# A change to a kernel

A Trainium2 kernel in raw Bass. Each change is traced through the code before it is run; then its result is given, and at the end why.

## The inputs

From the reference program:

~~~python
D_MODEL = 1024
BATCH = 1
SEQ = 1024
DEPTH = 2
N_A = max(1, DEPTH // 2)
N_B = DEPTH - N_A
D_RNN = 1280
RNN_BLOCKS = 10
RNN_BW = D_RNN // RNN_BLOCKS
CONV_WIDTH = 4
LRU_C = 8.0
N_HEADS = 8
QK_NOPE = 128
QK_ROPE = 64
V_DIM = 128
KV_RANK = 256
Q_RANK = 384
ROPE_THETA = 10000.0
Q_BLOCK = 128
ATTN_SCALE = (QK_NOPE + QK_ROPE) ** -0.5
EPS = 1e-6
DA_HEADS = 8
DA_HEAD_DIM = 64
DA_WIDTH = DA_HEADS * 2 * DA_HEAD_DIM
SSD_WIDTH = D_MODEL
SSD_HEAD_DIM = 64
SSD_HEADS = SSD_WIDTH // SSD_HEAD_DIM
SSD_GROUPS = 2
SSD_STATE = 128
SSD_CONV = 4
SSD_CHUNK = 128
SSD_CONV_DIM = SSD_WIDTH + 2 * SSD_GROUPS * SSD_STATE
SW_HEADS = 16
SW_KV_HEADS = 2
SW_GQ = SW_HEADS // SW_KV_HEADS
SW_HEAD_DIM = 64
SW_WIDTH = SW_HEADS * SW_HEAD_DIM
SW_KV_WIDTH = SW_KV_HEADS * SW_HEAD_DIM
WINDOW = 128
EPS_2 = 1e-5
N_EVEN = (DEPTH + 1) // 2
N_ODD = DEPTH // 2
EVEN_IN = 4 * DA_WIDTH + SSD_WIDTH + SSD_CONV_DIM + SSD_HEADS
ODD_IN = 2 * SW_WIDTH + 2 * SW_KV_WIDTH
def setup_inputs(seed=0):
    out = dict(first_inputs(seed))
    for name, value in second_inputs(seed + 1).items():
        if name != "x":
            out[name + "_2"] = value
    return out
def setup_inputs(seed=0):
    import zlib
    import numpy as np
    out = dict(_drawn_inputs(seed))
    spreads = {}
    factors = {'norm_a': 4.263,
     'b_rg': 8.0,
     'b_ig': 8.0,
     'norm_kv': 8.0,
     'kv_norm': 8.0,
     'norm_b': 8.0,
     'q_norm': 8.0,
     'norm_a_2': 2.871,
     'conv_b_a_2': 3.682,
     'ssd_norm_a_2': 4.879,
     'lambda_q1_a_2': 4.699,
     'lambda_k1_a_2': 8.0,
     'subln_a_2': 8.0,
     'norm_c_2': 8.0,
     'b_in_c_2': 5.678,
     'final_norm_2': 22.661,
     'd_skip_a_2': 7.371,
     'sinks_c_2': 36.39}
    for name, (base, spread) in spreads.items():
        noise = np.random.default_rng([zlib.crc32(name.encode()), seed]).standard_normal(out[name].shape)
        drawn = base * np.exp(spread * noise) if base else spread * noise
        out[name] = __import__('jax').numpy.asarray(drawn.astype(out[name].dtype))
    for name, factor in factors.items():
        out[name] = (out[name] * factor).astype(out[name].dtype)
    return out
~~~

## The kernel

This version passes the check below. Parts that the changes do not touch are left out, as marked.

~~~python
from contextlib import ExitStack
import numpy as np
import concourse.bass as bass
from concourse import mybir
from concourse.alu_op_type import AluOpType as ALU
F32 = mybir.dt.float32
F32R = mybir.dt.float32r
ACT = mybir.ActivationFunctionType
AX = mybir.AxisListType
P = 128
S = 1024
HALF = 512
D = 1024
DT = D // P
QT = S // P
QG = 2 * P
RNN_TILES = 10
MLA_HEADS, Q_KT, KV_KT = 8, 3, 2
MLA_SCALE = 192.0 ** -0.5
DA_HEADS = 8
DA_SCALE = 64.0 ** -0.5
# ... lines 22 to 26 left out
BIG = 1e30
# ... lines 28 to 34 left out
VEC, _at = {}, 0
for _n, _w in VEC_LAYOUT:
    VEC[_n] = _at
    _at += _w
VECS = _at
# ... lines 40 to 46 left out
class Core:
# ... lines 48 to 51 left out
    def sem(self, name):
        return self.ctx.enter_context(self.nc.semaphore(name))
    def sems(self, prefix, names):
        s = {n: self.nc.alloc_semaphore(name=f"{prefix}_{n}") for n in names.split()}
        self.stage_sems += s.values()
        return s
# ... lines 58 to 63 left out
        self.sp = self.pe = self.act = self.dve = self.pool = None
    def sync(self, program):
        self.sp = program
# ... lines 67 to 97 left out
class Link:
    def __init__(self, eng, sem, per=0, b=0):
        self.eng, self.sem, self.base, self.n = eng, sem, per * b, 0
    def __call__(self, ins):
        self.n += 1
        ins.then_inc(self.sem, 1)
        self.eng.wait_ge(self.sem, self.base + self.n)
def bank(ap, n):
    return ap[:, n * HALF:(n + 1) * HALF]
def as_f32(ap):
    return ap.bitcast(F32)
class Tile:
    def __init__(self, j0, h, per, i):
        self.slot = (j0 + h) % 2
        self.before = (j0 + h) // 2 + (per // 2) * i
        self.first = isinstance(self.before, int) and self.before == 0
def load_ahead(sp, k, j0, h, per, i, further=0, shift=None):
    t = Tile(j0, h + 2, per, i)
    sp.wait_ge(k.w_lo[t.slot], t.before)
    sp.dma_start(k.w_raw[:, t.slot, :],
                 k.stream[bass.ds((k.shift if shift is None else shift) + j0 + 2 + h + per * i + further, 1)].rearrange("a p c -> (a p) c")
                 ).then_inc(k.w_loaded[t.slot], 16)
def split_hi(act, k, t, width=DT * P):
    act.wait_ge(k.w_loaded[t.slot], t.before * 16 + 16)
    if not t.first:
        act.wait_ge(k.tile_done[t.slot], t.before)
    act.activation(k.w_hi_sb[:, t.slot, 0:width], k.w_raw[:, t.slot, 0:width],
                   ACT.Copy).then_inc(k.w_hi[t.slot], 1)
def split_lo(dve, k, t, width=DT * P):
    dve.wait_ge(k.w_hi[t.slot], t.before + 1)
    dve.tensor_tensor(k.w_lo_sb[:, t.slot, 0:width], k.w_raw[:, t.slot, 0:width],
                      as_f32(k.w_hi_sb[:, t.slot, 0:width]), ALU.subtract).then_inc(k.w_lo[t.slot], 1)
def three_passes(pe, out, w_hi, w_lo, x_hi, x_lo, first, last):
    pe.matmul(out, w_hi, x_hi, start=first, stop=False)
    pe.matmul(out, w_hi, x_lo, start=False, stop=False)
    return pe.matmul(out, w_lo, x_hi, start=False, stop=last)
def wait_tile(pe, k, t):
    pe.wait_ge(k.w_lo[t.slot], t.before + 1)
    if not t.first:
        pe.wait_ge(k.acc_free[t.slot], t.before)
def multiply_part(pe, k, t, acc, kt, kts, wk0=0, x0=0):
    w = slice((wk0 + kt) * P, (wk0 + kt + 1) * P)
    for n in range(2):
        mm = three_passes(pe, bank(acc, n), k.w_hi_sb[:, t.slot, w], k.w_lo_sb[:, t.slot, w],
                          bank(k.xh[:, x0 + kt, :], n), bank(k.xl[:, x0 + kt, :], n), kt == 0, kt == kts - 1)
    return mm
def multiply(pe, k, t, acc, kts, wk0=0, x0=0, operand=None):
    for kt in range(kts):
        if operand is not None:
            pe.wait_ge(operand[0], operand[1] + kt + 1)
        mm = multiply_part(pe, k, t, acc, kt, kts, wk0, x0)
    return mm
STATS = "ss v sd chain diag rb"
def stats_pe_sum(pe, k, s, b, ss, inv, squares_sum=None):
# ... lines 152 to 154 left out
    for t in range(QT):
        mm = pe.matmul(ss[:, t:t + 1], sq[:, t * P:(t + 1) * P], k.inv_col[:, inv:inv + 1],
                       start=True, stop=True)
    mm.then_inc(s["ss"], 1)
def stats_pe_spread(pe, k, s, b, rb):
    pe.wait_ge(s["diag"], b * QT + QT)
    for n in range(2):
        mm = pe.matmul(bank(rb, n), k.ones[:, :], bank(k.stat_diag, n), start=True, stop=True)
    mm.then_inc(s["rb"], 1)
# ... lines 164 to 166 left out
def stats_dve(dve, k, s, b, ss, eps):
    v, sd, r, u = (k.stat[:, n, :] for n in range(4))
    dve.wait_ge(s["ss"], b + 1)
    dve.tensor_scalar(v, ss[:, 0:QT], eps, None, ALU.add).then_inc(s["v"], 1)
    link = Link(dve, s["chain"], 5, b)
    dve.wait_ge(s["sd"], b + 1)
    link(dve.reciprocal(r, sd))
    link(dve.tensor_tensor(u, r, r, ALU.mult))
    link(dve.tensor_tensor(u, u, v, ALU.mult))
    link(dve.tensor_scalar(u, u, -0.5, 1.5, ALU.mult, ALU.add))
    link(dve.tensor_tensor(r, r, u, ALU.mult))
    for t in range(QT):
        dve.tensor_scalar(k.stat_diag[:, t * P:(t + 1) * P], k.ident[:, :], r[:, t:t + 1], None,
# ... lines 180 to 257 stand in the diff
    return slice(h * HALF, (h + 1) * HALF)
def newton(link, dve, v, sd, r, u):
    link(dve.reciprocal(r, sd))
    link(dve.tensor_tensor(u, r, r, ALU.mult))
    link(dve.tensor_tensor(u, u, v, ALU.mult))
    link(dve.tensor_scalar(u, u, -0.5, 1.5, ALU.mult, ALU.add))
    link(dve.tensor_tensor(r, r, u, ALU.mult))
def scale_weights(dve, k, t, gain, done):
    dve.wait_ge(k.w_loaded[t.slot], t.before * 16 + 16)
    w = k.w_raw[:, t.slot, :].rearrange("p (a c) -> p a c", c=P)
    g = k.vec[:, VEC[gain]:VEC[gain] + DT].unsqueeze(2).to_broadcast([P, DT, P])
    dve.tensor_tensor(w, w, g, ALU.mult).then_inc(done, 1)
class Begun:
    def __init__(self, k, prefix, y0, raw, totals):
        self.k, self.y0, self.raw, self.totals = k, y0, raw, totals
        self.j0, self.split = k.tile, 0
        self.s = k.sems(prefix, " ".join(f"in{n}" for n in range(len(raw))) + " hi lo")
    def tile(self, q):
        return Tile(self.j0, q, 2, 0)
    def load(self, sp, d):
        n = len(self.raw)
        if d >= n:
            sp.wait_ge(self.s["lo"], d - n + 1)
        sp.dma_start(self.raw[d % n], self.k.y_dram[self.y0 + d][:, half(0)]).then_inc(self.s[f"in{d % n}"], 16)
    def high(self, act, d, y=None):
        k, n = self.k, len(self.raw)
        if y is None:
            act.wait_ge(self.s[f"in{d % n}"], 16 * (d // n) + 16)
            y = self.raw[d % n]
        act.activation(k.xh[:, d, half(0)], y, ACT.Copy).then_inc(self.s["hi"], 1)
    def low(self, dve, d, y=None):
        k, n = self.k, len(self.raw)
        if y is None:
            y = self.raw[d % n]
        dve.wait_ge(self.s["hi"], d + 1)
        dve.tensor_tensor(k.xl[:, d, half(0)], y, as_f32(k.xh[:, d, half(0)]), ALU.subtract).then_inc(self.s["lo"], 1)
    def part(self, pe, d):
        k = self.k
        w = slice(d * P, (d + 1) * P)
        pe.wait_ge(self.s["lo"], d + 1)
        for q in range(2):
            t = self.tile(q)
            if d == 0:
                wait_tile(pe, k, t)
            mm = three_passes(pe, self.totals[q], k.w_hi_sb[:, t.slot, w], k.w_lo_sb[:, t.slot, w],
                              k.xh[:, d, half(0)], k.xl[:, d, half(0)], d == 0, d == DT - 1)
            if d == DT - 1:
                mm.then_inc(k.tile_done[t.slot], 1)
def project_halves(k, c, prefix, y0, kts, after, out=None, gain=None, begun=None, own=None):
# ... lines 307 to 310 left out
    tiles = 2 * DT
# ... lines 312 to 314 left out
    ahead = 2 if after != "end" else 0
    double = after == "a2"
    eps = EPS1 if after == "latent" else EPS2
    s = k.sems(prefix, "in0 in1 in2 in3 in4 in5 in6 in7 in8 piece0 piece1 piece_hi piece_lo hi lo one one2 sum sum2 ss v sd "
                       "chain diag rb gg scaled nhi nlo ws stored" + (" quarter late" if after == "end" else ""))
    def sb(name, shape, dt=F32):
        return c.enter_context(nc.sbuf_tensor(prefix + "_" + name, shape, dt))
# ... lines 322 to 334 left out
        x2h, x2l = (sb(n, [P, extra, S], F32R) for n in ("hi", "lo"))
# ... lines 336 to 340 left out
    def load_rest(sp):
        for q in (2, 3):
            t = tile(q)
            sp.wait_ge(k.w_lo[t.slot], t.before)
            sp.dma_start(k.w_raw[:, t.slot, :], k.stream[row(q)]).then_inc(k.w_loaded[t.slot], 16)
        for n in range(n_raw):
            sp.wait_ge(begun.s["lo"], max(d for d in range(kts - 1) if d % n_raw == n) + 1)
# ... lines 348 to 359 left out
    high = [k.xh[:, d, :] for d in range(DT)] + [x2h[:, d, :] for d in range(extra)]
    low = [k.xl[:, d, :] for d in range(DT)] + [x2l[:, d, :] for d in range(extra)]
# ... lines 362 to 380 left out
    def resid(q):
# ... lines 382 to 387 left out
    def load_piece(sp, q):
        if q >= 2:
            sp.wait_ge(s["piece_lo"], q - 1)
        sp.dma_start(w2[:, q % 2, :], k.stream[row(q) + 1][:, 0:extra * P]).then_inc(s[f"piece{q % 2}"], 16)
    def load_weights(sp, q):
        t = tile(q)
        sp.wait_ge(k.w_lo[t.slot], t.before)
        sp.dma_start(k.w_raw[:, t.slot, :], k.stream[row(q)]).then_inc(k.w_loaded[t.slot], 16)
        if extra and q < tiles:
            load_piece(sp, q)
    def piece_high(act, q):
        act.wait_ge(s[f"piece{q % 2}"], 16 * (q // 2) + 16)
        act.activation(w2h[:, q % 2, :], w2[:, q % 2, :], ACT.Copy).then_inc(s["piece_hi"], 1)
# ... lines 401 to 410 left out
    def operand_high(act, q):
# ... lines 412 to 414 left out
        if gain is None:
            act.activation(high[d][:, half(h)], y, ACT.Copy).then_inc(s["hi"], 1)
        else:
            act.activation(high[d][:, half(h)], y, ACT.Identity,
                           scale=k.vec[:, VEC[gain] + d:VEC[gain] + d + 1]).then_inc(s["hi"], 1)
    def operand_low(dve, q):
        h, d = divmod(q, kts)
        y = source(q)[0]
        dve.wait_ge(s["hi"], q - q0 + 1)
        if gain is None:
            dve.tensor_tensor(low[d][:, half(h)], y, as_f32(high[d][:, half(h)]), ALU.subtract).then_inc(s["lo"], 1)
        else:
            dve.scalar_tensor_tensor(out=low[d][:, half(h)], in0=y, scalar=k.vec[:, VEC[gain] + d:VEC[gain] + d + 1],
                                     in1=as_f32(high[d][:, half(h)]), op0=ALU.mult, op1=ALU.subtract
                                     ).then_inc(s["lo"], 1)
    def load_y(sp, q):
        h, d = divmod(q, kts)
        n = q - q0
        if n >= n_raw:
            sp.wait_ge(s["lo"], n - n_raw + 1)
# ... lines 435 to 439 left out
        ahead_.high, ahead_.low = operand_high, operand_low
    @block.sync
    def _(sp):
# ... lines 443 to 461 left out
        if after == "end":
            for d in range(DT):
                sp.wait_ge(s["scaled"], d + 1)
                sp.dma_start(out[d][:, half(0)], k.resid[:, d, half(0)]).then_inc(s["stored"], 16)
# ... lines 466 to 472 left out
    def _(pe):
        def part(q, kt):
            t = tile(q)
            if kt < DT:
                w = slice(kt * P, (kt + 1) * P)
                w_hi, w_lo = k.w_hi_sb[:, t.slot, w], k.w_lo_sb[:, t.slot, w]
            else:
                w = slice((kt - DT) * P, (kt - DT + 1) * P)
                w_hi, w_lo = w2h[:, q % 2, w], w2l[:, q % 2, w]
            x = half(q // DT)
            return three_passes(pe, total(q), w_hi, w_lo, high[kt][:, x], low[kt][:, x], kt == 0, kt == kts - 1)
# ... lines 484 to 504 left out
                pe.wait_ge(s["sum"], tiles)
# ... lines 506 to 515 left out
        def spread(h):
            pe.wait_ge(s["diag"], (2 if double else 1) * HS * (h + 1))
            if double:
                pe.matmul(factors(h, 0), k.ones[:, :], sum2[:, half(h)], start=True, stop=True)
            pe.matmul(factors(h), k.ones[:, :], k.stat_diag[:, half(h)], start=True, stop=True
                      ).then_inc(s["rb"], 1)
# ... lines 522 to 527 left out
        if begun is None:
# ... lines 529 to 536 left out
            rest = kts - (2 if done else 4)
# ... lines 538 to 604 left out
    def _(act):
# ... lines 606 to 625 left out
        for q in range(tiles - end):
# ... lines 627 to 642 left out
            if double:
                if q >= ring:
                    act.wait_ge(s["sum2"], q - ring + 2)
                act.activation(sq2[:, q % ring, :], resid(q), ACT.Square,
                               scale=k.vec[:, VEC["final1"] + q % DT:VEC["final1"] + q % DT + 1]
# ... lines 648 to 689 left out
            pool.tensor_tensor(k.stat_sq[:, at], k.stat_sq[:, at], sq[:, q % ring, :], ALU.add).then_inc(s["sum"], 1)
# ... lines 691 to 694 left out
        pool.wait_ge(s["sum"], tiles)
# ... lines 696 to 698 left out
    def _(dve):
# ... lines 700 to 747 left out
        def norm(h, ds):
            if ds[0] == 0:
                dve.wait_ge(s["rb"], h + 1)
# ... lines 751 to 774 left out
        def quarter_variance(c):
            dve.wait_ge(s["ss"], c + 2)
# ... lines 777 to 786 left out
        def finish():
# ... lines 788 to 796 left out
            dve.wait_ge(s["rb"], 2)
# ... lines 798 to 804 left out
            dve.wait_ge(s["rb"], 3)
            for d in range(DT):
                quarter_scaled(1, d)
        for q in range(tiles - end):
# ... lines 809 to 812 left out
            if q and q + 2 < tiles + ahead:
                dve.tensor_tensor(resid(q), total(q), resid(q), ALU.add).then_inc(k.acc_free[t.slot], 1)
# ... lines 815 to 818 left out
            if not q or q + 2 >= tiles + ahead:
                dve.tensor_tensor(resid(q), total(q), resid(q), ALU.add).then_inc(k.acc_free[t.slot], 1)
# ... lines 821 to 839 left out
def softplus_front(link, dve, x, neg, mag):
    link(dve.tensor_scalar(neg, x, -1.0, None, ALU.mult))
    return dve.tensor_tensor(mag, x, neg, ALU.max)
# ... lines 843 to 849 left out
        link(dve.scalar_tensor_tensor(out=p, in0=p, scalar=c, in1=w, op0=ALU.add, op1=ALU.mult))
    link(dve.scalar_tensor_tensor(out=p, in0=p, scalar=1.0, in1=u, op0=ALU.add, op1=ALU.mult))
    link(dve.tensor_scalar(p, p, 2.0, None, ALU.mult))
    link(dve.scalar_tensor_tensor(out=out, in0=x, scalar=0.0, in1=p, op0=ALU.max, op1=ALU.add))
class Ahead:
    count = 6
    def __init__(self, k, c):
        def sb(name, shape, dt=F32):
            return c.enter_context(k.nc.sbuf_tensor("out_a_" + name, shape, dt))
# ... lines 859 to 862 left out
def rglru(k, d, const, rows, ahead, factor):
# ... lines 864 to 867 left out
    s = k.sems("rnn", "u0 row triu half r_in0 r_in1 rg_done edge conv taps sg tg thr thi a t a2 v root bi bt "
                      "scan scan0 y y0 bt0 stored dlink mag e lam_sum lam g_front")
    def sb(name, cols=S, dt=F32):
        return d.enter_context(nc.sbuf_tensor("rnn_" + name, [P, cols], dt))
# ... lines 872 to 877 left out
    ahead.last = (y, s["y0"], 1)
    r_w = d.enter_context(nc.sbuf_tensor("rnn_r", [P, 2, 2 * P], F32))
    dw = d.enter_context(nc.sbuf_tensor("rnn_decay", [P, 7, RNN_TILES], F32))
# ... lines 881 to 893 left out
    def _(sp):
        def load_x(b):
            t = x_tile(b)
            sp.wait_ge(k.w_lo[t.slot], t.before)
            sp.dma_start(k.w_raw[:, t.slot, :], k.stream[3 * b]).then_inc(k.w_loaded[t.slot], 16)
        def load_g(b):
            t = g_tile(b)
            sp.wait_ge(k.w_lo[t.slot], t.before)
            sp.dma_start(k.w_raw[:, t.slot, :], k.stream[3 * b + (1 if b <= last else 2)]).then_inc(k.w_loaded[t.slot], 16)
        def load_gates(b):
            if b >= 2:
                sp.wait_ge(s["rg_done"], b - 1)
            sp.dma_start(r_w[:, b % 2, :], k.stream[3 * b + 2][:, 0:2 * P]).then_inc(s[f"r_in{b % 2}"], 16)
# ... lines 907 to 913 left out
        for b in range(RNN_TILES):
# ... lines 915 to 925 left out
            if b == last:
                for q in (2, 3):
                    ahead.load_weights(sp, q)
                for q in range(RNN_TILES, 16):
                    ahead.load_y(sp, q)
            sp.wait_ge(s["y"], b + 1)
            sp.dma_start(k.y_dram[b], y[:, :]).then_inc(s["stored"], 16)
        sp.wait_ge(s["triu"], 16)
        sp.wait_ge(s["stored"], 16 * RNN_TILES)
    @block.tensor
    def _(pe):
        for b in range(RNN_TILES):
# ... lines 938 to 944 stand in the diff
            for n in range(2):
                for g in range(2):
                    w = slice(g * P, g * P + P)
                    mm = pe.matmul(bank(gates[g], n), r_w[:, b % 2, w], bank(conv_x(b), n), start=True, stop=True)
            mm.then_inc(s["rg_done"], 1)
            if b < last:
                g = g_tile(b + 1)
                wait_tile(pe, k, g)
                for kt in range(DT):
                    mm = multiply_part(pe, k, g, k.acc[:, g.slot, :], kt, DT)
# ... lines 955 to 960 stand in the diff
            x = x_tile(b)
            if b:
                act.wait_ge(k.acc_free[x.slot], x.before + 1)
            else:
                act.wait_ge(s["u0"], 1)
            if b >= 2:
                act.wait_ge(s["bi"], b - 1)
            act.activation(conv_x(b), u[:, 3:S + 3], ACT.Identity, scale=col("conv_w", 30 + b),
                           bias=col("conv_b", b)).then_inc(s["conv"], 1)
        def reset_input(b):
            act.wait_ge(s["rg_done"], b + 1)
            act.activation(thr[:, :], gates[0], ACT.Tanh, scale=0.5, bias=col("b_rg", b)).then_inc(s["thr"], 1)
            if b:
# ... lines 974 to 981 stand in the diff
                act.wait_ge(s["g_front"], 1)
                for q in range(4):
                    ahead.high(act, q)
                split_hi(act, k, g_tile(b + 1))
            if b == last:
                reset_input(b)
                ahead.high(act, 4)
            act.wait_ge(k.acc_free[g.slot], g.before + 1)
            act.activation(tg[:, :], sg[:, :], ACT.Tanh, scale=0.5).then_inc(s["tg"], 1)
            if b < last:
                split_hi(act, k, g_tile(b + 1))
                front(b + 1)
                split_hi(act, k, x_tile(b + 2))
            else:
                for q in range(5, ahead.count):
                    ahead.high(act, q)
            if b == 0:
                act.wait_ge(s["lam_sum"], 4)
                act.activation(k.small[:, 3:5], k.small[:, 0:2], ACT.Exp).then_inc(s["lam"], 1)
                act.wait_ge(s["half"], 4)
                act.wait_ge(s["dlink"], 19)
# ... lines 1003 to 1005 left out
            act.activation(a[:, :], thr[:, :], ACT.Exp, scale=k.decay[:, 0, b:b + 1],
                           bias=k.decay[:, 0, b:b + 1]).then_inc(s["a"], 1)
            act.wait_ge(s["sg"], b + 1)
            act.activation(t[:, :], thr[:, :], ACT.Tanh, scale=k.decay[:, 1, b:b + 1],
# ... lines 1010 to 1014 left out
                    ahead.piece_high(act, q)
            act.wait_ge(s["v"], b + 1)
            act.activation(a2[:, :], t[:, :], ACT.Sqrt).then_inc(s["root"], 1)
        for q in range(ahead.count, RNN_TILES):
            ahead.high(act, q)
    @block.vector
# ... lines 1021 to 1029 stand in the diff
            dve.wait_ge(s["e"], 1)
            softplus_back(link, dve, minus, dw[:, 3, :], dw[:, 4, :], dw[:, 5, :], dw[:, 6, :], dw[:, 1, :])
            link(dve.tensor_scalar(k.decay[:, 0, :], dw[:, 1, :], -4.0, None, ALU.mult))
            link(dve.tensor_scalar(k.decay[:, 1, :], dw[:, 1, :], 4.0, None, ALU.mult))
        def lambda_sums():
            link = Link(dve, s["lam_sum"])
            dve.wait_ge(s["row"], 16)
            for n in range(2):
                a_, b_ = ROW["lq1"] + 128 * n, ROW["lk1"] + 128 * n
                link(dve.tensor_tensor(prod[:, :], k.row[:, a_:a_ + 64], k.row[:, b_:b_ + 64], ALU.mult))
                link(dve.tensor_reduce(k.small[:, n:n + 1], prod[:, :], AX.X, ALU.add))
        def lambda_scale():
            link = Link(dve, s["lam_sum"])
            link.n = 4
            dve.wait_ge(s["lam"], 1)
            link(dve.tensor_tensor(k.small[:, 2:3], k.small[:, 3:4], k.small[:, 4:5], ALU.subtract))
            link(dve.tensor_scalar(k.neg_lam[:, :], k.small[:, 2:3], LAMBDA_INIT, -1.0, ALU.add, ALU.mult))
        def front(b):
# ... lines 1048 to 1054 left out
                dve.tensor_tensor(u[:, 3:S + 3], u[:, 3:S + 3], factor[:, :], ALU.mult).then_inc(s["u0"], 1)
            dve.wait_ge(s["conv"], b + 1)
            link = Link(dve, s["taps"], 3, b)
            for tap in (2, 1, 0):
                link(dve.scalar_tensor_tensor(out=conv_x(b), in0=u[:, tap:tap + S], scalar=col("conv_w", 10 * tap + b),
                                              in1=conv_x(b), op0=ALU.mult, op1=ALU.add))
        dve.memset(u[:, 0:3], 0.0).then_inc(s["edge"], 1)
# ... lines 1062 to 1068 stand in the diff
            if b:
                dve.wait_ge(s["y"], b)
            if b == last:
                split_lo(dve, k, g_tile(b + 1))
                for q in range(2):
# ... lines 1074 to 1079 stand in the diff
            dve.wait_ge(s["tg"], b + 1)
            dve.scalar_tensor_tensor(out=sg[:, :], in0=tg[:, :], scalar=1.0, in1=sg[:, :],
                                     op0=ALU.add, op1=ALU.mult).then_inc(s["sg"], 1)
            if b < last:
                split_lo(dve, k, g_tile(b + 1))
                front(b + 1)
                split_lo(dve, k, x_tile(b + 2))
# ... lines 1087 to 1091 left out
            if b == last:
                for q in range(4, ahead.count):
                    ahead.low(dve, q)
# ... lines 1095 to 1169 left out
def mla_inputs(k, c, ka, kb, rope, tables):
# ... lines 1171 to 1175 left out
    s = k.sems("mlai", "table ws ra rot kah kac kbl one sum tanh stored0 stored1 normed free hi lo " + STATS)
    shift = k.shift
    def sb(name, shape):
        return c.enter_context(nc.sbuf_tensor("mlai_" + name, shape, F32))
# ... lines 1180 to 1206 left out
    def _(pe):
        for h in range(2, count - 2):
            if h == 2:
                pe.wait_ge(k.w_lo[tile(h).slot], tile(h).before + 1)
            else:
                wait_tile(pe, k, tile(h))
            multiply(pe, k, tile(h), acc(h), DT).then_inc(k.tile_done[tile(h).slot], 1)
            if h == 4:
                pe.wait_ge(s["sum"], 1)
# ... lines 1216 to 1218 left out
            if h == 7:
                pe.wait_ge(s["sum"], 3)
# ... lines 1221 to 1223 left out
        def part(h, n):
            t, w = tile(h), slice(order[n] * P, (order[n] + 1) * P)
            for b in range(2):
                mm = three_passes(pe, bank(acc(h), b), k.w_hi_sb[:, t.slot, w], k.w_lo_sb[:, t.slot, w],
                                  bank(k.xh[:, order[n], :], b), bank(k.xl[:, order[n], :], b), n == 0, n == DT - 1)
            if n == DT - 1:
                mm.then_inc(k.tile_done[t.slot], 1)
            if n < len(places) and h == count - 1:
                mm.then_inc(s["free"], 1)
        front = 3
# ... lines 1234 to 1243 left out
    def _(pool):
        pool.wait_ge(s["one"], 2)
        pool.tensor_tensor(k.stat_sq[:, :], k.stat_sq[:, :], sq[:, 0, :], ALU.add).then_inc(s["sum"], 1)
        for n in range(2):
            pool.wait_ge(s["one"], 4 + n)
            pool.wait_ge(s["sum"], 1 + n)
            pool.tensor_tensor(sum_q[:, :], sum_q[:, :], sq[:, n, :], ALU.add).then_inc(s["sum"], 1)
        pool.wait_ge(s["sum"], 3)
    @block.scalar
    def _(act):
        for h in range(count):
            t = tile(h)
            if h == count - 2:
                act.wait_ge(s["normed"], len(places))
                for n, d in enumerate(places):
                    act.wait_ge(s["free"], n + 1)
                    act.activation(k.xh[:, d, :], latents[n], ACT.Copy).then_inc(s["hi"], 1)
# ... lines 1261 to 1265 left out
            if h < KV_KT:
                act.activation(ckv[:, h, :], acc(h), ACT.Copy).then_inc(k.acc_free[t.slot], 1)
            elif h == KV_KT:
                act.wait_ge(s["rot"], 1)
                act.activation(ka[0:64, :], t12[:, 0, :], ACT.Copy).then_inc(s["kah"], 1)
                act.activation(ka[64:128, :], t12[:, 0, :], ACT.Copy).then_inc(s["kac"], 1)
            elif h < gate0:
                act.activation(cq[:, h - KV_KT - 1, :], acc(h), ACT.Copy).then_inc(k.acc_free[t.slot], 1)
            else:
                prev = tile(h - 1)
                act.wait_ge(k.acc_free[prev.slot], prev.before + 1)
                act.activation(tg[:, :], acc(h), ACT.Tanh, scale=0.5).then_inc(s["tanh"], 1)
# ... lines 1278 to 1349 left out
def mla_heads(k, c, ka, kb, rope, ready, kept):
# ... lines 1351 to 1353 left out
    tiles = [(name, b) for b in range(MLA_HEADS) for name in (MLA_ORDER if b % 2 == 0 else "vqk")]
# ... lines 1355 to 1357 left out
    def sb(name, shape, dt=F32):
        return c.enter_context(nc.sbuf_tensor("mlah_" + name, shape, dt))
# ... lines 1360 to 1387 left out
    def width(name, b):
# ... lines 1389 to 1432 left out
    def _(pe):
# ... lines 1434 to 1511 left out
        for b in range(MLA_HEADS):
            more = b < last
            for t in range(QT):
                parts = pieces(t)
                def rest():
# ... lines 1517 to 1555 left out
    def _(act):
# ... lines 1557 to 1599 left out
        for b in range(MLA_HEADS):
            more = b < last
            for t in range(QT):
# ... lines 1603 to 1619 left out
                if not more and t == 7:
                    act.wait_ge(k.tile_done[begun.tile(0).slot], begun.tile(0).before + 1)
                    split_hi(act, k, begun.tile(2))
# ... lines 1623 to 1644 left out
    def _(dve):
        def maximum(b, t):
# ... lines 1647 to 1651 left out
            if at:
                dve.tensor_tensor_reduce(out=probs[t % 2][:, 0:at], in0=k.aux[:, t % 2, 0:at], in1=mask[:, 0:at],
                                         scale=-MLA_SCALE, scalar=BIG, op0=ALU.add, op1=ALU.min,
# ... lines 1655 to 1679 left out
        def lower(name, b):
            t, par = tile(name, b), b % 2
            hi, lo = (kh[par], kl[par]) if name == "k" else (qh[par], ql[par])
# ... lines 1683 to 1708 left out
        for part in range(4):
# ... lines 1710 to 1765 left out
        split_lo(dve, k, begun.tile(2))
# ... lines 1767 to 1777 left out
def differential_attention(k, d, tables):
# ... lines 1779 to 1784 left out
    def sb(name, shape, dt=F32):
        return d.enter_context(nc.sbuf_tensor("da_" + name, shape, dt))
# ... lines 1787 to 1814 left out
        load_ahead(sp, k, j0, 2, per, 0, shift=shift)
# ... lines 1816 to 1839 left out
                mm.then_inc(s["half"] if n == 0 else k.tile_done[t.slot], 1)
# ... lines 1841 to 1960 left out
    def _(act):
# ... lines 1962 to 2012 left out
        def output(b, g_):
# ... lines 2014 to 2016 left out
            for e in range(2):
                t = 2 * g_ + e
                ins = act.activation(o[:, b % 2, t * P:(t + 1) * P], out_v[:, e * P:(e + 1) * P], ACT.Identity,
                                     scale=inv_sum[:, b % 2, t:t + 1])
# ... lines 2021 to 2079 left out
    def _(dve):
# ... lines 2081 to 2104 left out
        def maximum(b, t):
# ... lines 2106 to 2108 left out
            for m in range(2):
                dve.wait_ge(s["s_full"], 2 * (QT * b + t) + m + 1)
                dve.tensor_tensor_reduce(out=probs[m][:, 0:nk], in0=k.aux[:, m, 0:nk], in1=mask[:, S - nk:S],
                                         scale=-DA_SCALE, scalar=BIG, op0=ALU.add, op1=ALU.min,
# ... lines 2113 to 2206 left out
class Chunks:
    def __init__(self, k, c):
# ... lines 2209 to 2213 left out
        def sb(name, shape):
            return c.enter_context(nc.sbuf_tensor("ssd_" + name, shape, F32))
# ... lines 2216 to 2294 left out
        act.activation(ef, ef, ACT.Relu, scale=-1.0).then_inc(self.s["e2"], 1)
        act.wait_ge(self.s["e2"], b + 1)
        act.activation(ef, ef, ACT.Exp, scale=-1.0).then_inc(self.s["e"], 1)
def conv_tiles(k, m):
# ... lines 2299 to 2329 left out
    def _(act):
        def tile(i, h):
# ... lines 2332 to 2336 left out
            act.activation(xc[:, :], k.acc[:, t.slot, :], ACT.Identity,
                           scale=k.vec[:, bass.ds(VEC["conv_w2"] + 36 + b, 1)],
# ... lines 2339 to 2368 left out
def step_sizes_and_z(k, m):
# ... lines 2370 to 2379 left out
    x, neg, mag, e, u, v, p, da, cs, cst = (wk[:, n, :] for n in range(10))
# ... lines 2381 to 2408 left out
        load_ahead(sp, k, j0, 0, 2, 0, shift=m.shift)
# ... lines 2410 to 2511 left out
def ssd_chunks(k, m):
# ... lines 2513 to 2540 left out
        load_ahead(sp, k, j0, 0, 2, 0, shift=m.shift)
# ... lines 2542 to 2563 left out
    def _(pe):
        def front(b):
# ... lines 2566 to 2720 left out
    def _(dve):
# ... lines 2722 to 2760 left out
        def summed(b):
            y = yy[:, b % 2, :]
            dve.wait_ge(s["yd"], b + 1)
            if b:
                dve.wait_ge(s["y1"], 2 * b)
                dve.tensor_tensor(y, px, y, ALU.add).then_inc(s["y2"], 1)
            else:
                dve.wait_ge(*m.z_stored)
                dve.tensor_copy(y, px).then_inc(s["y2"], 1)
# ... lines 2770 to 2804 left out
def window_attention(k, c, d, const):
# ... lines 2806 to 2811 left out
    def sb(name, shape, dt=F32R):
        return c.enter_context(nc.sbuf_tensor("sw_" + name, shape, dt))
# ... lines 2814 to 2824 left out
    acc = k.acc[:, j0 % 2, :]
# ... lines 2826 to 2886 left out
        for kt in range(QT):
# ... lines 2888 to 2890 left out
        for kt in range(DT):
# ... lines 2892 to 2948 left out
    def act_slopes(act, p, par):
        for e in range(2):
            act.activation(bias[:, par, e, :], dist[:, :], ACT.Copy,
                           scale=k.row[:, bass.ds(ROW["slopes8"] + 2 * p + e, 1)]).then_inc(s["slope"], 1)
# ... lines 2953 to 2959 left out
    def _(act):
# ... lines 2961 to 2978 left out
        def pair(i, par, last):
            p = 2 * i + par
            for n in range(QT):
# ... lines 2982 to 2989 left out
                if last:
                    if n == 0:
                        act.wait_ge(k.tile_done[g_tile(i, par).slot], g_tile(i, par).before + 1)
                        split_hi(act, k, begun.tile(1))
# ... lines 2994 to 2998 left out
                    if n == 7:
                        act.wait_ge(k.tile_done[begun.tile(0).slot], begun.tile(0).before + 1)
                        split_hi(act, k, begun.tile(2))
# ... lines 3002 to 3035 left out
        dve.tensor_tensor(t[:, 6, :], t[:, 5, :], t[:, 4, :], ALU.add).then_inc(s["sum"], 1)
# ... lines 3037 to 3043 left out
    def _(dve):
# ... lines 3045 to 3062 left out
        def pair(i, par, last):
            p = 2 * i + par
            for n in range(QT):
# ... lines 3066 to 3083 left out
                if last:
                    if n == 0:
                        split_lo(dve, k, begun.tile(1))
# ... lines 3087 to 3090 left out
                    if n == 7:
                        split_lo(dve, k, begun.tile(2))
# ... lines 3093 to 3098 left out
def build(nc, stream, x_t, const, tables, vec, rows, out, y_dram, g_dram, z_dram, cs_dram, stop=99):
    with ExitStack() as ctx:
        k = Core(nc, ctx)
        k.stream, k.y_dram, k.g_dram, k.z_dram, k.cs_dram = stream, y_dram, g_dram, z_dram, cs_dram
        k.const = const
        def sb(name, shape, dt=F32):
            return ctx.enter_context(nc.sbuf_tensor(name, shape, dt))
        k.resid = sb("resid", [P, DT, S])
        k.xh = sb("operand_hi", [P, DT, S], F32R)
        k.xl = sb("operand_lo", [P, DT, S], F32R)
        k.w_raw = sb("w_raw", [P, 2, DT * P])
        k.w_hi_sb = sb("w_hi", [P, 2, DT * P], F32R)
        k.w_lo_sb = sb("w_lo", [P, 2, DT * P], F32R)
        k.vec = sb("vec", [P, VECS])
        k.row = sb("row", [P, ROWS])
        k.ident = sb("ident", [P, P])
        k.ones = sb("ones", [P, P])
        k.triu = sb("triu", [P, P])
        k.inv_col = sb("inv_col", [P, 8])
        k.small = sb("small", [P, 8])
# ... lines 3119 to 3125 left out
        k.acc = ctx.enter_context(nc.psum_tensor("acc", [P, 2, S], F32))
        k.aux = ctx.enter_context(nc.psum_tensor("aux", [P, 2, S], F32))
        k.positional = k.sem("positional")
        for name in ("w_loaded", "w_hi", "w_lo", "tile_done", "acc_free"):
# ... lines 3130 to 3136 left out
            elif name == "tile_done":
# ... lines 3138 to 3168 left out
def pack(x, norm_a, w_in_a, conv_w, conv_b, w_rg, b_rg, w_ig, b_ig, lru_lambda, w_out_a, norm_kv,
# ... lines 3170 to 3206 left out
    stream = np.concatenate(rows)
# ... lines 3208 to 3219 left out
    vec = np.zeros((P, VECS), np.float32)
    for name, part in parts.items():
# ... lines 3222 to 3231 left out
    x_t = np.ascontiguousarray(x[0].T).reshape(DT, P, S)
    return stream, x_t, vec, row
def constants():
    p, j = np.arange(P)[:, None], np.arange(QG)[None]
    ident = np.eye(P)
    mask = np.concatenate([np.where(j > p, -BIG, 0), np.where(j > p + P, -BIG, 0)], 1)
    dist = np.concatenate([np.where((d >= 0) & (d < P), d, BIG) for d in (p - j, P + p - j)], 1)
    const = np.concatenate([ident, mask, np.triu(np.ones((P, P))), dist], 1).astype(np.float32)
    pos = np.arange(S, dtype=np.float32)
    inv = (np.float32(10000.0) ** (-np.arange(0, 64, 2, dtype=np.float32) / np.float32(64))).astype(np.float32)
    ang = (inv[:, None] * pos[None]).astype(np.float32)
    cos, sin = np.cos(ang), np.sin(ang)
    rope = np.concatenate([cos, cos, -sin, sin], 0)
    alibi_q, alibi_k = np.zeros((P, S)), np.zeros((P, S))
    alibi_q[64], alibi_q[65] = -pos, 1.0
    alibi_k[64], alibi_k[65] = 1.0, pos
    return const, np.stack([rope, alibi_q, alibi_k]).astype(np.float32)
def kernel(**inputs):
    import concourse.bacc as bacc
    from concourse.bass_utils import run_bass_kernel_spmd
    stream, x_t, vec, rows = pack(**{n: np.asarray(a) for n, a in inputs.items()})
# ... lines 3253 to 3264 left out
~~~

## The check

Each version is built for the chip and then run in the instruction-level simulator with its race detector on. The run must end, and the outputs must be finite and agree with the reference within bounds. A version can fail by a data race, a semaphore race, a deadlock, NaN or inf, wrong values, a read of memory that it has not written, or a refusal by the build. The simulator fills memory that was never written with NaN and refuses most reads of bytes that still belong to an earlier tile.

## Change 1, to the kernel above

~~~diff
--- before.py
+++ after.py
@@ -180,78 +180,146 @@
                           ALU.mult).then_inc(s["diag"], 1)
 def begin(k, e, x_t, const, vec, factor, ahead):
     nc = k.nc
-    s = k.sems("begin", "vecs ident x0 x1 x2 x3 x4 x5 x6 x7 fill sqr sum hi lo spread " + STATS)
+    s = k.sems("begin", "gain vecs ident front0 front1 front_hi front_lo x0a hi0 lo0 x0 x1 x2 x3 x4 x5 x6 x7 fill sqr sum "
+                        "hi lo spread " + STATS)
     ss, rb = k.aux[:, 1, :], k.aux[:, 0, :]
     tiles = Tile(0, 0, 2, 0), Tile(0, 1, 2, 0)
     sq = e.enter_context(nc.sbuf_tensor("begin_sq", [P, 2, S], F32))
     ahead.free = ((s["rb"], 1),)
     ahead.factor_ready = s["spread"]
+    ahead.spread = lambda pe: stats_pe_spread(pe, k, s, 0, rb)
     block = Stage()
+    front, rest = slice(0, 2 * P), slice(2 * P, DT * P)
     def gain(d):
         return k.vec[:, VEC["norm_a"] + d:VEC["norm_a"] + d + 1]
     @block.sync
     def _(sp):
-        sp.dma_start(k.w_raw[:, 0, :], k.stream[0]).then_inc(k.w_loaded[0], 16)
-        sp.dma_start(k.vec[:, :], vec).then_inc(s["vecs"], 16)
-        for d in range(DT):
+        sp.dma_start(k.resid[:, 0, half(0)], x_t[0][:, half(0)]).then_inc(s["x0a"], 16)
+        sp.dma_start(k.resid[:, 0, half(1)], x_t[0][:, half(1)]).then_inc(s["x0"], 16)
+        sp.dma_start(k.w_raw[:, 1, front], k.stream[1][:, front]).then_inc(s["front1"], 16)
+        sp.dma_start(k.resid[:, 1, :], x_t[1]).then_inc(s["x1"], 16)
+        for t in range(2):
+            sp.dma_start(k.w_raw[:, t, rest], k.stream[t][:, rest]).then_inc(k.w_loaded[t], 16)
+        for d in range(2, DT):
             sp.dma_start(k.resid[:, d, :], x_t[d]).then_inc(s[f"x{d}"], 16)
-            if d == 3:
-                sp.dma_start(k.w_raw[:, 1, :], k.stream[1]).then_inc(k.w_loaded[1], 16)
+        sp.dma_start(k.vec[:, DT:VECS], vec[:, DT:VECS]).then_inc(s["vecs"], 16)
         sp.dma_start(k.ident[:, :], const[:, 0:128]).then_inc(s["ident"], 16)
     @block.tensor
     def _(pe):
-        wait_tile(pe, k, tiles[0])
-        multiply(pe, k, tiles[0], k.acc[:, 0, :], DT, operand=(s["lo"], 0)).then_inc(k.tile_done[tiles[0].slot], 1)
-        wait_tile(pe, k, tiles[1])
-        for kt in range(DT):
-            mm = multiply_part(pe, k, tiles[1], k.acc[:, 1, :], kt, DT)
+        def part(q, kt):
+            w = slice(kt * P, (kt + 1) * P)
+            if kt == 0:
+                pe.wait_ge(s["front_lo"], q + 1)
+            if kt == 2:
+                wait_tile(pe, k, tiles[q])
+            for n in range(2):
+                if kt == 0 and n == 0:
+                    pe.wait_ge(s["lo0"], 1)
+                else:
+                    pe.wait_ge(s["lo"], kt + 1)
+                mm = three_passes(pe, bank(k.acc[:, q, :], n), k.w_hi_sb[:, q, w], k.w_lo_sb[:, q, w],
+                                  bank(k.xh[:, kt, :], n), bank(k.xl[:, kt, :], n), kt == 0, kt == DT - 1)
             if kt == DT - 1:
-                mm.then_inc(k.tile_done[tiles[1].slot], 1)
-            if kt == 5:
+                mm.then_inc(k.tile_done[q], 1)
+        pe.wait_ge(s["fill"], 1)
+        for n in range(10):
+            pe.matmul(ss[:, HALF:HALF + P], k.ones[:, :], k.ones[:, :], start=True, stop=True)
+        for kt in range(DT - 2):
+            for q in range(2):
+                part(q, kt)
+        for q in range(2):
+            part(q, DT - 2)
+            if q:
                 pe.wait_ge(s["fill"], 6)
                 pe.wait_ge(s["sum"], DT - 1)
                 stats_pe_sum(pe, k, s, 0, ss, 0)
-        stats_pe_spread(pe, k, s, 0, rb)
+            part(q, DT - 1)
     @block.scalar
     def _(act):
-        act.wait_ge(s["fill"], 1)
-        act.activation(k.small[:, 7:8], k.ones[:, 0:1], ACT.Identity)
-        split_hi(act, k, tiles[0])
-        act.wait_ge(s["vecs"], 16)
-        for d in range(DT):
+        def high(d):
             act.wait_ge(s[f"x{d}"], 16)
             act.activation(k.xh[:, d, :], k.resid[:, d, :], ACT.Identity, scale=gain(d)).then_inc(s["hi"], 1)
-        split_hi(act, k, tiles[1])
-        for d in range(DT):
+        def front_high(q):
+            act.wait_ge(s[f"front{q}"], 16)
+            act.activation(k.w_hi_sb[:, q, front], k.w_raw[:, q, front], ACT.Copy).then_inc(s["front_hi"], 1)
+        def rest_high(q):
+            act.wait_ge(k.w_loaded[q], 16)
+            act.activation(k.w_hi_sb[:, q, rest], k.w_raw[:, q, rest], ACT.Copy).then_inc(k.w_hi[q], 1)
+        def square(d):
             if d >= 3:
                 act.wait_ge(s["sum"], d - 2)
             to = sq[:, d % 2, :] if d else k.stat_sq[:, :]
             act.activation(to, k.resid[:, d, :], ACT.Square).then_inc(s["sqr"], 1)
+        act.dma_start(k.w_raw[:, 0, front], k.stream[0][:, front]).then_inc(s["front0"], 16)
+        act.dma_start(k.vec[:, 0:DT], vec[:, 0:DT]).then_inc(s["gain"], 16)
+        act.wait_ge(s["fill"], 1)
+        act.activation(k.small[:, 7:8], k.ones[:, 0:1], ACT.Identity)
+        front_high(0)
+        act.wait_ge(s["gain"], 16)
+        for n, name in ((0, "x0a"), (1, "x0")):
+            act.wait_ge(s[name], 16)
+            act.activation(k.xh[:, 0, half(n)], k.resid[:, 0, half(n)], ACT.Identity, scale=gain(0)
+                           ).then_inc(s["hi" if n else "hi0"], 1)
+        front_high(1)
+        high(1)
+        rest_high(0)
+        rest_high(1)
+        for d in range(2, DT):
+            high(d)
+            square(d - 2)
+        square(DT - 2)
+        square(DT - 1)
+        act.wait_ge(s["vecs"], 16)
         act.wait_ge(k.tile_done[tiles[0].slot], 1)
         act.activation(ahead.u[:, 3:S + 3], k.acc[:, 0, :], ACT.Copy).then_inc(k.acc_free[tiles[0].slot], 1)
+        split_hi(act, k, Tile(0, 0, 2, 1))
         stats_act(act, k, s, 0)
-        split_hi(act, k, Tile(0, 0, 2, 1))
+        ahead.exp_magnitude(act)
         act.wait_ge(s["rb"], 1)
         act.activation(factor[:, :], rb, ACT.Copy).then_inc(s["spread"], 1)
     @block.vector
     def _(dve):
-        dve.memset(k.ones[:, :], 1.0).then_inc(s["fill"], 1)
-        for n, width in enumerate((1024, 384, 256, 128, 512)):
-            dve.memset(k.inv_col[:, n:n + 1], 1.0 / width).then_inc(s["fill"], 1)
-        split_lo(dve, k, tiles[0])
-        for d in range(DT):
+        def low(d):
             dve.wait_ge(s["hi"], d + 1)
             dve.scalar_tensor_tensor(out=k.xl[:, d, :], in0=k.resid[:, d, :], scalar=gain(d),
                                      in1=as_f32(k.xh[:, d, :]), op0=ALU.mult, op1=ALU.subtract).then_inc(s["lo"], 1)
-        split_lo(dve, k, tiles[1])
-        for d in range(1, DT):
+        def front_low(q):
+            dve.wait_ge(s["front_hi"], q + 1)
+            dve.tensor_tensor(k.w_lo_sb[:, q, front], k.w_raw[:, q, front], as_f32(k.w_hi_sb[:, q, front]),
+                              ALU.subtract).then_inc(s["front_lo"], 1)
+        def rest_low(q):
+            dve.wait_ge(k.w_hi[q], 1)
+            dve.tensor_tensor(k.w_lo_sb[:, q, rest], k.w_raw[:, q, rest], as_f32(k.w_hi_sb[:, q, rest]),
+                              ALU.subtract).then_inc(k.w_lo[q], 1)
+        def summed(d):
             dve.wait_ge(s["sqr"], d + 1)
             if d > 1:
                 dve.wait_ge(s["sum"], d - 1)
             dve.tensor_tensor(k.stat_sq[:, :], k.stat_sq[:, :], sq[:, d % 2, :], ALU.add).then_inc(s["sum"], 1)
+        dve.memset(k.ones[:, :], 1.0).then_inc(s["fill"], 1)
+        for n, width in enumerate((1024, 384, 256, 128, 512)):
+            dve.memset(k.inv_col[:, n:n + 1], 1.0 / width).then_inc(s["fill"], 1)
+        front_low(0)
+        for n in range(2):
+            dve.wait_ge(s["hi" if n else "hi0"], 1)
+            dve.scalar_tensor_tensor(out=k.xl[:, 0, half(n)], in0=k.resid[:, 0, half(n)], scalar=gain(0),
+                                     in1=as_f32(k.xh[:, 0, half(n)]), op0=ALU.mult, op1=ALU.subtract
+                                     ).then_inc(s["lo" if n else "lo0"], 1)
+        front_low(1)
+        low(1)
+        rest_low(0)
+        rest_low(1)
+        for d in range(2, DT):
+            low(d)
+            if d >= 4:
+                summed(d - 3)
+        for d in range(DT - 3, DT):
+            summed(d)
+        dve.wait_ge(s["vecs"], 16)
+        ahead.magnitude(dve)
+        split_lo(dve, k, Tile(0, 0, 2, 1))
         dve.wait_ge(s["ident"], 16)
         stats_dve(dve, k, s, 0, ss, EPS1)
-        split_lo(dve, k, Tile(0, 0, 2, 1))
     return block
 HS = QT // 2
 def half(h):
@@ -938,7 +1006,11 @@
             if b < last:
                 x = x_tile(b + 1)
                 wait_tile(pe, k, x)
-                multiply(pe, k, x, k.acc[:, x.slot, :], DT).then_inc(k.tile_done[x.slot], 1)
+                for kt in range(DT):
+                    mm = multiply_part(pe, k, x, k.acc[:, x.slot, :], kt, DT)
+                    if b == 0 and kt == 2:
+                        ahead.spread(pe)
+                mm.then_inc(k.tile_done[x.slot], 1)
             pe.wait_ge(s[f"r_in{b % 2}"], 16 * (b // 2) + 16)
             pe.wait_ge(s["taps"], 3 * b + 3)
             pe.wait_ge(s["thi"], b)
@@ -955,6 +1027,16 @@
                     if b == last - 1 and kt == 3:
                         mm.then_inc(s["g_front"], 1)
                 mm.then_inc(k.tile_done[g.slot], 1)
+    minus = dw[:, 0, :]
+    def magnitude(dve):
+        link = Link(dve, s["dlink"])
+        link(dve.tensor_scalar(minus, k.vec[:, VEC["lam"]:VEC["lam"] + RNN_TILES], -1.0, None, ALU.mult))
+        softplus_front(link, dve, minus, dw[:, 1, :], dw[:, 2, :]).then_inc(s["mag"], 1)
+        return link
+    def exp_magnitude(act):
+        act.wait_ge(s["mag"], 1)
+        act.activation(dw[:, 3, :], dw[:, 2, :], ACT.Exp, scale=-1.0).then_inc(s["e"], 1)
+    ahead.magnitude, ahead.exp_magnitude = magnitude, exp_magnitude
     @block.scalar
     def _(act):
         def front(b):
@@ -974,8 +1056,6 @@
                 act.wait_ge(s["scan"], b)
             act.activation(thi[:, :], gates[1], ACT.Tanh, scale=0.5, bias=col("b_ig", b)).then_inc(s["thi"], 1)
         front(0)
-        act.wait_ge(s["mag"], 1)
-        act.activation(dw[:, 3, :], dw[:, 2, :], ACT.Exp, scale=-1.0).then_inc(s["e"], 1)
         for b in range(RNN_TILES):
             g = g_tile(b)
             if b == last:
@@ -1021,9 +1101,7 @@
     def _(dve):
         def constants():
             link = Link(dve, s["dlink"])
-            minus = dw[:, 0, :]
-            link(dve.tensor_scalar(minus, k.vec[:, VEC["lam"]:VEC["lam"] + RNN_TILES], -1.0, None, ALU.mult))
-            softplus_front(link, dve, minus, dw[:, 1, :], dw[:, 2, :]).then_inc(s["mag"], 1)
+            link.n = 2
             for name, width in (("b_rg", 10), ("b_ig", 10), ("conv_w2", 48), ("conv_b2", 12)):
                 at = slice(VEC[name], VEC[name] + width)
                 dve.tensor_scalar(k.vec[:, at], k.vec[:, at], 0.5, None, ALU.mult).then_inc(s["half"], 1)
@@ -1062,7 +1140,6 @@
         dve.wait_ge(s["edge"], 1)
         dve.wait_ge(ahead.factor_ready, 1)
         front(0)
-        constants()
         for b in range(RNN_TILES):
             g = g_tile(b)
             dve.wait_ge(k.tile_done[g.slot], g.before + 1)
@@ -1074,6 +1151,8 @@
                     ahead.low(dve, q)
             dve.tensor_tensor(sg[:, :], k.acc[:, g.slot, :], factor[:, :], ALU.mult
                               ).then_inc(k.acc_free[g.slot], 1)
+            if not b:
+                constants()
             if b == last:
                 for q in (2, 3):
                     ahead.low(dve, q)
~~~

### Trace

1. Hunks in order.
- `begin` semaphores: adds `gain front0 front1 front_hi front_lo x0a hi0 lo0`.
- `begin` setup: adds `ahead.spread`, and the slices `front` = columns 0:256 and `rest` = 256:1024.
- SP: x tile 0 in halves, weight tiles in front and rest, vec columns from 8 on.
- PE: `part(q, kt)` interleaves the two tiles; ten warm-up matmuls into `ss[:, 512:640]`; the spread leaves this block.
- ACT: two DMAs of its own, halves, fronts, rests, squares interleaved; `split_hi` moved before `stats_act`; `exp_magnitude` added.
- DVE: the matching lows, sums interleaved, `magnitude`, `split_lo` moved before `stats_dve`.
- `rglru` PE: spread at b=0, kt=2.
- `rglru`: `minus`, `magnitude` and `exp_magnitude` defined; the old ones removed from ACT and `constants`; `link.n = 2`; `constants()` moved after the b=0 `sg` write.

2. Loads. Does every byte of the first weight tiles, x and vec get written before a read? Slot 0 front comes from the ACT queue (`front0`), slot 1 front from SP (`front1`), and both rests count `w_loaded[t]` to 16. Together they cover 0:1024. x tile 0 halves signal `x0a` and `x0`, and ACT waits on both. Vec 0:8 signals `gain` and 8:VECS signals `vecs`. ACT waits `gain` before the first scaled activation, and DVE reaches `gain(0)` only after `hi0`. This requires `VEC["norm_a"]` to be 0; VEC_LAYOUT is left out, though `pack` lists norm_a first. Each semaphore here has one DMA, so no partial count can satisfy a wait.

3. Operand counts. ACT makes hi0=1, hi=1 (half 1), hi=2 (`high(1)`), then hi=3..8. DVE half 0 waits hi0 and raises lo0; half 1 waits hi>=1 and raises lo to 1; `low(d)` waits hi>=d+1 and raises lo to d+1. PE at kt=0, n=0 waits lo0; at n=1 lo>=1; at kt=5 lo>=6; at kt=7 lo>=8. Each matches the tile it reads.

4. Weights on PE. For kt 0 and 1 the slices are columns 0:256, covered by `front_lo >= q+1`. `front_high(0)` precedes `front_high(1)`, and DVE uses the same order. From kt=2, `wait_tile` needs w_lo[q]>=1, raised by `rest_low(q)` after w_hi[q]>=1. The ACT order front0, halves, front1, high(1), rest 0, rest 1 is mirrored on DVE, so neither waits on something behind its own queue.

5. Accumulation. q selects `k.acc[:, q]` and n its bank, so four distinct banks are open, each started once at kt=0 and stopped at kt=7. The final loop runs part(0,6), part(0,7), part(1,6), statistics, part(1,7). Interleaving groups in separate banks clears nothing of one another, which agrees with the Trainium skill's PSUM page on zero regions: `first_mm` reaches only its own bank.

6. Warm-up matmuls: do they read unwritten data or hurt `ss`? They wait fill>=1, which is the memset of `ones`. They write columns 512:640 of `ss`, the second bank of that half, while the statistics use columns 0:8 in the first. Only PE touches the second bank then. Fp32 `ones` is already a stationary operand in the spread.

7. Squares and sums, looking for a cycle or an overwrite.
- ACT runs high(2), square(0), high(3), square(1), high(4), square(2), high(5), square(3). Square(3) waits sum>=1 because it reuses `sq[1]`.
- DVE runs low(2), low(3), low(4), summed(1). Summed(1) needs sqr>=2, given after high(3), so sum=1 arrives.
- Middle trip: square(4) waits sum>=2, from summed(2) after low(5), which needs hi=6; high(5) comes before square(3).
- Last: square(7) waits sum>=5, from summed(5), which needs sqr>=6, i.e. square(5).
- Sums run for 1..4 and then 5..7, ending at 7, the count PE waits for.
No cycle, and each `sq` half is consumed before reuse.

8. Tail of `begin`. PE raises tile_done[0] at part(0,7), before the statistics. ACT copies acc 0 to `u` (acc_free[0]=1), then `split_hi(Tile(0,0,2,1))`, with slot 0 and before=1, waits w_loaded[0]>=32. That load is in SP lines left out; the printed loader form waits only w_lo[0]>=1, already raised. It cannot overwrite `w_raw` under a front read: front_high feeds front_low, and front_low precedes rest_low on DVE's FIFO. DVE's `split_lo` waits w_hi[0]>=2, then `stats_dve` waits ss and gives v; ACT `stats_act` gives sd. DVE's `magnitude` precedes its `split_lo` and needs only `vecs`, so ACT's wait on `mag` is met.

9. Moved spread: could PE at x tile 1 wait on something that needs PE? `wait_tile` needs w_lo[0]>=2 and acc_free[0]>=1, both issued before any need of `rb`. At kt=2 the spread waits diag>=8, which depends on ss (already issued by PE), v, sd and ident. Then rb=1 releases ACT's copy into `factor`. The spread writes `k.aux[:, 0]`, whereas the open groups are in `k.acc[:, 0]`. The next gate matmuls wait `taps`, which follows `front(0)` on DVE, which waits `factor_ready` after ACT's read of rb. That closes a bank clash too, whichever banks `gates` names.

10. Softplus split. `magnitude` links minus (dlink 1) and neg (dlink 2), then raises mag. `exp_magnitude` waits mag and raises e. `constants` resumes at n=2, waits e>=1 and ends at the same 19 that ACT waits for. `minus` is visible to both closures. `dw` is written first by DVE, after all its sums.

11. Moved `constants()`. Do any readers come earlier now? The halved `b_rg` and `b_ig` are read by the tanh gates; at b=0 ACT first waits half>=4 and dlink>=19 after `front(1)`. The decay factors are used after that. DVE inside `constants()` needs only e, already raised in `begin`. `front(0)` reads conv_w and conv_b, which are not halved. No new cycle.

12. Names and order of building. `ahead.magnitude` is set in `rglru`, while `begin`'s programs use it; they already use `ahead.u`, and `Stage.sync` only stores the program, so the lookup is late. `half` is a module-level function found at call time. Eight added semaphores are small against the 256 on the core, of which some are reserved. The new operands are SBUF slices on ACT and DVE, and act-issued DMAs are HWDGE copies without a cast.

13. Weighing. No fault was met. The riskiest new access is PE's early read of the first two weight columns, closed by `pe.wait_ge(s["front_lo"], q + 1)`; next is the mid-group spread, closed by its bank and by `factor_ready`. The remaining doubt is the unseen vec layout and unseen SP lines. The forecast is a pass.

Verdict before the run: it passes the check (chance of passing: 88 in 100).

### Result

The version passed the check. It also gave the right result on a Trainium2 chip.

## Why change 1 passed

A near version failed with a data race:

~~~text
RaceCondition: Single-core race (core 0)
READ(vec) without proper synchronization with prior op WRITE(vec) that updates begin_vecs to 16, but this READ only waited on begin_vecs >= 0. The prior op is SDMA packets on HWDGE queue of SP (qSPDynamicHW) engines 0,1,2,3,4,5,6,7,8,9,10,11,12,13,14,15 (#12 on engine 0).
Prior Instruction I-64 :  SP DMACopy out=[dt.float32@vec_set+8:[[238, 128], [1, 230]]] in=[dt.float32@in_vec_set+8:[[238, 128], [1, 230]]] queue=qSPDynamicHW mode=Copy oob_is_err=True cce_op=AluOpType.bypass single_packet=False ant_dge_precooked=True  update:S[begin_vecs]+=16
[cut]
~~~

From that version to this one:

~~~diff
--- before.py
+++ after.py
@@ -316,4 +316,5 @@
         for d in range(DT - 3, DT):
             summed(d)
+        dve.wait_ge(s["vecs"], 16)
         ahead.magnitude(dve)
         split_lo(dve, k, Tile(0, 0, 2, 1))
~~~

Change 1 splits the load of `vec`. ACT loads columns 0:8 with `gain`; SP loads columns 8 to 238 with `vecs`, near the end of its queue. The early work on DVE reads only the gain columns. The first DVE read beyond them is `ahead.magnitude(dve)`, which takes `k.vec[:, VEC["lam"]:VEC["lam"] + RNN_TILES]`.

The line that keeps it right is `dve.wait_ge(s["vecs"], 16)` directly before that call. ACT's own wait on `vecs` does not order it: ACT waits on `mag` after DVE has produced it, so nothing passes from ACT's wait to DVE before the read.

The near version lacks only that DVE line. Its message names a READ of `vec` against SP instruction I-64, a copy starting at element 8 with 230 columns, and says the read waited on `begin_vecs >= 0`. The reader is not named; likely it is the first `tensor_scalar` of `magnitude`. The deciding rule comes from the code and the message: the consumer's engine must be ordered after the DMA's completion, here by a wait for its full increment. The DMA page says the same: only the full 16 means all data landed. In the kernel before the change, this read stood in `constants()`, after `factor_ready`, which ACT's chain raises after its wait on `vecs`. The near version on a chip: not run.

The trace in hindsight. Step 2 came nearest, pairing 8:VECS with `vecs`, but it followed only the gain reads on DVE. Step 8 noted that `magnitude` "needs only `vecs`" without quoting DVE's own wait, the line on which the near version turns; step 13 ranked the weight fronts as riskiest instead. Recounted: `hi` 8, `lo` 8, `sum` 7, `fill` 6, `dlink` resumed at 2. Steps 2, 8 and 9 rested partly on left-out lines: the vec layout, the SP load that brings slot 0 to 32, the tile that `x_tile(1)` names. The pass settles these for this build; the message's start at element 8 of 238 also confirms the split.

To carry over. When one load is split into an early and a late part, check every engine that reads the late part, and each read moved earlier, for a wait of its own or a chain from an engine that has already waited.
